# A change to a kernel

A Trainium2 kernel in raw Bass. Each change is traced through the code before it is run; then its result is given, and at the end why.

## The inputs

From the reference program:

~~~python
D_MODEL = 1024
BATCH = 1
SEQ = 1024
DEPTH = 1
PLE_DIM = 256
ATTN_HEADS = 8
ATTN_KV_HEADS = 2
ATTN_HEAD_DIM = 64
ATTN_GROUPS = ATTN_HEADS // ATTN_KV_HEADS
WINDOW = 128
ATTN_BLOCK = 128
ROPE_THETA = 10000.0
DN_HEADS = 4
DN_HEAD_DIM = 128
DN_CONV = 4
DN_CHUNK = 64
D_FF = 4 * D_MODEL
EPS = 1e-6
ATTN_Q = ATTN_HEADS * ATTN_HEAD_DIM
ATTN_KV = ATTN_KV_HEADS * ATTN_HEAD_DIM
DN_W = DN_HEADS * DN_HEAD_DIM
MIX_WIDTH = ATTN_Q + DN_W
SPLIT_SIZES = (ATTN_Q, ATTN_KV, ATTN_KV, DN_W, DN_W, DN_W, DN_W, DN_HEADS, DN_HEADS)
D_IN = sum(SPLIT_SIZES)
CONV_CH = 3 * DN_W
D_MIX = D_MODEL
POOL_WINDOWS = (2, 4, 8, 16)
POOL_GROUPS = len(POOL_WINDOWS)
POOL_CH = 64
POOL_WIDTH = POOL_GROUPS * POOL_CH
MAX_WIN = max(POOL_WINDOWS)
HGRN_WIDTH = D_MIX - POOL_WIDTH
HGRN_HEAD_DIM = 128
HGRN_HEADS = HGRN_WIDTH // HGRN_HEAD_DIM
CHUNK = 64
D_FF_2 = 4 * D_MODEL
RMS_EPS = 1e-5
IN_WIDTH = POOL_WIDTH + 4 * HGRN_WIDTH
_drawn_inputs = setup_inputs
def setup_inputs(seed=0):
    out = dict(first_inputs(seed))
    for name, value in second_inputs(seed + 1).items():
        if name != "x":
            out[name + "_2"] = value
    return out
def setup_inputs(seed=0):
    import zlib
    import numpy as np
    out = dict(_drawn_inputs(seed))
    spreads = {}
    factors = {'norm_mix': 3.431,
     'dn_norm': 5.731,
     'sinks': 64.0,
     'norm_mlp': 8.507,
     'norm_ple': 200.0,
     'p': 6.068,
     'w_ple_gate': 8.0,
     'w_ple_proj': 6.09}
    for name, (base, spread) in spreads.items():
        noise = np.random.default_rng([zlib.crc32(name.encode()), seed]).standard_normal(out[name].shape)
        drawn = base * np.exp(spread * noise) if base else spread * noise
        out[name] = __import__('jax').numpy.asarray(drawn.astype(out[name].dtype))
    for name, factor in factors.items():
        out[name] = (out[name] * factor).astype(out[name].dtype)
    return out
~~~

## The kernel

This version passes the check below. Parts that the changes do not touch are left out, as marked.

~~~python
from contextlib import ExitStack
import numpy as np
import concourse.bass as bass
from concourse import mybir
F32 = mybir.dt.float32
F32R = mybir.dt.float32r
I32 = mybir.dt.int32
ACT = mybir.ActivationFunctionType
ALU = mybir.AluOpType
AX_X = mybir.AxisListType.X
P = 128
SEQ = 1024
D = 1024
KT = D // P
HALF = 512
HD = 64
QH, KVH = 8, 2
# ... lines 18 to 48 left out
USES_OUT = 2 * KT - 1
# ... lines 50 to 55 left out
V_MLP2 = V_WO2 + USES_OUT
SM = 32
C_IDENT, C_ONES, C_TRI, C_DECAY, C_SMALL = 0, P, 2 * P, 3 * P, 4 * P
C_ROWS = C_SMALL + 6 * SM
C_POOLT = C_ROWS + 3 + 64
C_POOLW = C_POOLT + 2 * 16
C_EPS = C_POOLW + 2
CONSTS = C_EPS + 6
# ... lines 64 to 69 left out
P_SCALE = P_SINK + QH
# ... lines 71 to 73 left out
E_1, E_128, E_2, E_ONE, E_ZERO = range(5)
def constants():
# ... lines 76 to 98 left out
    c[:, C_EPS + E_1] = EPS1
    c[:, C_EPS + E_128] = P * EPS1
    c[:, C_EPS + E_2] = EPS2
    c[:, C_EPS + E_ONE] = 1.0
# ... lines 103 to 106 left out
    half = HD // 2
    inv = (1.0 / (np.float32(10000.0) ** (np.arange(half, dtype=np.float32) * np.float32(2.0 / HD)))).astype(np.float32)
# ... lines 109 to 113 left out
def build(nc, w_stream, w_up, w_down, x_t, p_t, params, pool_w, consts, att_masks, rope_cos, rope_sin, h_spill, h_ops,
          out_t):
    ctx = ExitStack()
    with ctx:
# ... lines 118 to 129 left out
        out_sq = place("out_sq", [P, KT, SEQ], F32, x_at)
# ... lines 131 to 139 left out
        r_tok = place("r_tok", [P, SEQ])
        tmp = place("tmp", [P, 2, SEQ])
        cst = place("cst", [P, CONSTS])
# ... lines 143 to 147 left out
        w_sum = place("w_sum", [P, HALF])
# ... lines 149 to 151 left out
        mix = work
        A = [res[:, n, :] for n in range(KT)]
        B = [work[:, KT + n, :] for n in range(KT)]
        pairs = ctx.enter_context(nc.psum_tensor("pairs", [P, 2, SEQ], F32))
        mid = ctx.enter_context(nc.psum_tensor("mid", [P, 4, HALF], F32))
        mid01 = mid[:, 0:2, :].rearrange("p a b -> p (a b)")
# ... lines 158 to 164 stand in the diff
        def fours(t, first):
            return t[:, first:first + 2, :].rearrange("p a (b n) -> p (a b) n", b=2)
        LEFT, RIGHT = slice(0, HALF), slice(HALF, SEQ)
        T1_HI, T1_LO = fours(work_r, 4), fours(work_r, 6)
        T2_HI, T2_LO = fours(work_r, 8), fours(work_r, 10)
        T3_HI, T3_LO = fours(work_r, 0), fours(work_r, 2)
        T4_HI, T4_LO = x_hi[:, 0:4, RIGHT], x_lo[:, 0:4, RIGHT]
        UP_X = {1: (x_hi[:, 0:4, LEFT], x_lo[:, 0:4, LEFT]), 2: (x_hi[:, 4:8, LEFT], x_lo[:, 4:8, LEFT]),
                3: (x_hi[:, 4:8, RIGHT], x_lo[:, 4:8, RIGHT]), 4: (T4_HI, T4_LO), 5: (T1_HI, T1_LO),
                6: (T2_HI, T2_LO), 7: (T3_HI, T3_LO)}
        OP_A, OP_B, OP_C = (T3_HI, T3_LO), UP_X[2], (T2_HI, T2_LO)
        DOWN_X = (OP_A, OP_B, OP_C, OP_A, OP_B, OP_A, OP_C)
        H_RAW = (out_sq[:, 0:4, LEFT], x_lo_raw[:, 0:4, LEFT])
        W_RAW = (fours(work, 4), fours(work, 6), out_sq[:, 4:8, RIGHT], x_lo_raw[:, 4:8, RIGHT])
        S1_DOWN = x_lo_raw[:, 0:4, RIGHT]
        def half_tiles(t, first):
# ... lines 181 to 186 stand in the diff
            return mid[:, g % 8, :] if g % 8 < 4 else pairs[:, (g % 8 // 2 + v0) % 2, (g % 2) * HALF:(g % 2 + 1) * HALF]
        DOWN_ADDS = (2, 1, 1, 2, 1, 2, 1)
        def added(b, c, q, m):
            return (b * DCH + c) * 40 + 4 * sum(DOWN_ADDS[:q]) + (m + 1) * DOWN_ADDS[q]
        def up_raw(u0, z):
            return w_raw[:, (u0 + z // 2) % 2, (z % 2) * HALF:(z % 2 + 1) * HALF]
# ... lines 193 to 197 left out
        def half_slot(w, u0, g):
            n = slot_index(g) ^ (2 * (u0 % 2))
            return w[:, n // 2, (n % 2) * HALF:(n % 2 + 1) * HALF]
# ... lines 201 to 220 left out
        PROJ_HI, PROJ_LO = x_hi[:, 0:2, RIGHT], x_hi[:, 2:4, RIGHT]
# ... lines 222 to 225 left out
        HEAD0 = (B[6], B[3], mix[:, KT - 1, :], B[5])
# ... lines 227 to 230 left out
        QUARTER = SEQ // 4
        norm_sums, norm_log, norm_rows = mid[:, 1, 0:QUARTER], tmp[:, 1, 0:QUARTER], mid[:, :, 0:QUARTER]
        LN1, INV1, LN2 = (B[4][:, n * QUARTER:(n + 1) * QUARTER] for n in range(3))
# ... lines 234 to 245 left out
        T_C, PAIRS_C = B[4][:, HALF:HALF + CH * SM], B[6][:, HALF:HALF + CH * SM]
        T_64, Y_64 = B[4][0:64, 0:HALF], B[6][64:P, 0:HALF]
# ... lines 248 to 254 left out
        ident = cst[:, C_IDENT:C_IDENT + P]
        ones = cst[:, C_ONES:C_ONES + P]
        tri = cst[:, C_TRI:C_TRI + P]
        decay_bias = cst[:, C_DECAY:C_DECAY + P]
        def const(n):
            return cst[:, C_SMALL + n * SM:C_SMALL + (n + 1) * SM]
# ... lines 261 to 270 left out
        def later(ap, w, j):
            first = (0, 3 * w, 5 * w)[j]
            return ap.rearrange("p (m t) -> p m t", t=6 * w)[:, :, first:first + (3 - j) * w]
        def row_mask(z):
            return cst[:, C_ROWS + z:C_ROWS + z + 1]
        def own(first, n):
            return cst[:, C_ROWS + first:C_ROWS + first + n].bitcast(I32)
        def eps(n):
            return cst[:, C_EPS + n:C_EPS + n + 1]
# ... lines 280 to 292 left out
        def from_banks(first_bank, banks, first, n, rows=slice(0, P)):
# ... lines 294 to 297 left out
        def sem(name):
            return ctx.enter_context(nc.semaphore(name))
        w_loaded = [sem("w_loaded0"), sem("w_loaded1")]
        idle_set = sem("idle_set")
        w_hi_done = sem("w_hi_done")
        w_split = sem("w_split")
        unit_started = sem("unit_started")
# ... lines 305 to 310 left out
        sq_done = sem("sq_done")
        acc_done = sem("acc_done")
        norm_psum = sem("norm_psum")
        ln_done = sem("ln_done")
        r_ready = sem("r_ready")
# ... lines 316 to 351 left out
        def _(sp):
            sp.dma_start(state[:, 0:2, :].rearrange("p a b -> p (a b)"), w_stream[0][:, 0:KT * SM]).then_inc(w_loaded[0], 16)
            sp.dma_start(par[:, :], params).then_inc(params_in, 16)
            for j in range(KT):
# ... lines 356 to 360 left out
                elif j == 3:
                    sp.dma_start(cst[:, :], consts).then_inc(consts_in, 16)
            sp.wait_ge(w_split, 2)
            sp.dma_start(w_raw[:, 1, :], w_stream[3]).then_inc(w_loaded[1], 16)
            def units(first, last):
                with sp.Fori(first // 2, last // 2) as i:
                    for k in range(2):
                        unit = w_stream[bass.ds(i * 2 + k, 1), :, :].rearrange("a p n -> (a p) n")
                        sp.wait_ge(w_split, i * 2 - 1 + k)
                        sp.dma_start(w_raw[:, k, :], unit).then_inc(w_loaded[k], 16)
            def mlp(b, u0, prefetch):
                def load_up(i, z):
                    unit = w_up[b, 2 * (i - 1) + z // 2]
                    sp.dma_start(up_raw(u0, z), unit[:, (z % 2) * HALF:(z % 2 + 1) * HALF]).then_inc(quad_in[z], 16)
# ... lines 375 to 403 left out
                sp.wait_ge(w_split, u0 + 1)
                load_up(1, A11)
                load_up(1, A12)
                sp.wait_ge(w_split, u0 + 2)
# ... lines 408 to 473 left out
            sp.wait_ge(w_split, UNITS - 2)
            sp.dma_start(w_raw[:, 0, :], w_stream[UNITS - 1]).then_inc(w_loaded[0], 16)
            mlp(1, U_MLP2, ())
            for n, half in enumerate((RIGHT, LEFT)):
                for j in range(KT):
                    sp.wait_ge(s["out_ready"], n * KT + j + 1)
                    sp.dma_start(out_t[:, j, half], res[:, j, half]).then_inc(s["out_stored"], 16)
            sp.wait_ge(s["out_stored"], 16 * 2 * KT)
        @block.gpsimd
        def _(pool):
            PIECES = [slice(n * QUARTER, (n + 1) * QUARTER) for n in range(4)]
            def split(slot, loaded, started, n):
                pool.wait_ge(w_loaded[slot], loaded)
                pool.wait_ge(unit_started, started)
# ... lines 488 to 490 left out
                ins.then_inc(w_hi_done, 1)
                pool.wait_ge(w_hi_done, n)
                for part in PIECES:
                    ins = nc.gpsimd.tensor_tensor(w_lo[:, slot, part], w_raw[:, slot, part], w_hi[:, slot, part], ALU.subtract)
                ins.then_inc(w_split, 1)
# ... lines 496 to 501 left out
            def proj_lo():
                pool.wait_ge(w_hi_done, U_PROJ)
# ... lines 504 to 507 left out
                ins.then_inc(w_split, 1)
# ... lines 509 to 521 left out
            pool.wait_ge(w_hi_done, U_PROJ + 1)
            for part in PIECES:
                ins = nc.gpsimd.tensor_tensor(w_lo[:, slot, part], w_raw[:, slot, part], w_hi[:, slot, part], ALU.subtract)
            ins.then_inc(w_split, 1)
# ... lines 526 to 529 left out
        def _(pe):
            def mm(out, w, x, start, stop):
                return nc.tensor.matmul(out, w, x, start=start, stop=stop)
            def product(unit, use, slot, pair, kts, col, stride, hi, lo, first=True, x_count=None, full=pair_full):
                part_of_product(unit, use, slot, pair, range(kts), kts, col, stride, hi, lo, first, x_count, full=full)
            def part_of_product(unit, use, slot, pair, some, kts, col, stride, hi, lo, first=True, x_count=None,
                                passes=(0, 1, 2), enter=0, full=pair_full, final=2, early=False):
                for kt in some:
                    if kt == enter and first and 0 in passes:
                        if early:
                            pe.wait_ge(w_hi_done, unit)
                        else:
                            pe.wait_ge(w_split, unit + 1)
                    if early and kt == enter and 2 in passes:
                        pe.wait_ge(w_split, unit + 1)
                    if kt == 0 and 0 in passes and (not isinstance(use, int) or use >= 3):
                        pe.wait_ge(evacuated, use - 1)
                    if x_count is not None:
                        pe.wait_ge(x_ready, x_count + kt)
                    a = kt * stride + col
                    whi, wlo = w_hi[:, slot, a:a + P], w_lo[:, slot, a:a + P]
                    for n in passes:
                        w, x = ((whi, hi), (whi, lo), (wlo, hi))[n]
                        for b in range(2):
                            ins = mm(pairs[:, pair, b * HALF:(b + 1) * HALF], w, x[kt][:, b * HALF:(b + 1) * HALF],
                                     kt == 0 and n == 0, kt == kts - 1 and n == final)
                            if first and kt == enter and n == 0 and b == 0:
                                ins.then_inc(unit_started, 1)
                    if kt == kts - 1 and final in passes:
                        ins.then_inc(full, 1)
                return ins
            X_HI = [x_hi[:, n, :] for n in range(KT)]
            X_LO = [x_lo[:, n, :] for n in range(KT)]
            def proj(unit, use, parity_unit, parity_use, x_count=None, full=pair_full):
                product(unit, use, parity_unit % 2, parity_use % 2, KT, 0, P, X_HI, X_LO, x_count=x_count, full=full)
            def next_head(u0, v0, h, steps, passes=(0, 1, 2)):
                for step in steps:
                    k, kt = divmod(step, KT)
                    part_of_product(u0 + h * 4 + 4 + k, v0 + h * 4 + 4 + k, (u0 + k) % 2, (v0 + k) % 2, [kt], KT, 0, P,
                                    X_HI, X_LO, passes=passes)
            HELD = 4 * KT - 3
            def output_part(u0, v0, x_count, steps, passes=(0, 1, 2)):
                for step in steps:
                    for n in range(7 * step // 4, 7 * (step + 1) // 4):
                        m, kt = divmod(n, KT - 1)
                        part_of_product(u0 + m, v0 + m, (u0 + m) % 2, (v0 + m) % 2, [kt], KT - 1 if m < KT - 1 else KT,
                                        0, P, X_HI, X_LO, x_count=x_count if m == 0 and 0 in passes else None,
                                        passes=passes)
# ... lines 578 to 580 left out
            def output_late_low(u0, v0, x_count, step):
                for n in range(7 * step // 4, 7 * (step + 1) // 4):
                    m, place_ = divmod(n, KT - 1)
                    for kt, p in LATE_LOW[place_]:
                        part_of_product(u0 + m, v0 + m, (u0 + m) % 2, (v0 + m) % 2, [kt], KT - 1 if m < KT - 1 else KT,
                                        0, P, X_HI, X_LO, x_count=x_count if m == 0 and p == 0 else None, passes=(p,),
                                        early=True)
            def output_rest(u0, v0, x_count):
                pe.wait_ge(x_ready, x_count + KT - 1)
                unit, hi, lo = u0 + KT, X_HI[KT - 1], X_LO[KT - 1]
                part_of_product(unit, v0 + KT - 1, unit % 2, (v0 + KT - 1) % 2, [KT - 1], KT, (KT - 1) * P, 0, X_HI, X_LO,
                                enter=KT - 1)
                for m in range(KT - 1):
                    use = v0 + KT + m
                    part_of_product(unit, use, unit % 2, use % 2, [0], 1, m * P, 0, [hi], [lo], first=False)
            def sum_rows(out2, src, sem_out):
                for b in range(2):
                    ins = mm(out2[:, b * HALF:(b + 1) * HALF], ones, src[:, b * HALF:(b + 1) * HALF], True, True)
                ins.then_inc(sem_out, 1)
            def quarter_sums(bank, src, sem_out, first=0):
                for q in range(4):
                    ins = mm(mid[32 * q:32 * q + 32, bank, first:first + QUARTER], ones[:, 0:32],
                             src[:, q * QUARTER:(q + 1) * QUARTER], True, True)
                ins.then_inc(sem_out, 1)
            def quarter_rows(first, src, sem_out):
                for q in range(4):
                    ins = mm(mid[:, q, first:first + QUARTER], ones[32 * q:32 * q + 1, :], src[32 * q:32 * q + 1, 0:QUARTER],
                             True, True)
                ins.then_inc(sem_out, 1)
            def square_sum(n, j, sq):
                pe.wait_ge(sq_done, n * KT + j + 1)
                for q in range(4):
                    ins = mm(norm_sums[32 * q:32 * q + 32, :], ones[:, 0:32], sq[:, q * QUARTER:(q + 1) * QUARTER],
                             j == 0, j == KT - 1)
                ins.then_inc(acc_done, 1)
            def log_rows(n):
                pe.wait_ge(ln_done, factors(n))
                for q in range(4):
                    ins = mm(norm_rows[:, q, :], ones[32 * q:32 * q + 1, :], norm_log[32 * q:32 * q + 1, :], True, True)
# ... lines 620 to 625 left out
            def high_first(unit, use, t, x_count, full=pair_full):
                if t < KT:
                    pe.wait_ge(hi_done, x_count + t)
                    part_of_product(unit, use, unit % 2, use % 2, [t], KT, 0, P, X_HI, X_LO, passes=(0, 2), full=full, final=1)
                if t >= X_LAG:
                    pe.wait_ge(x_ready, x_count + t - X_LAG)
                    part_of_product(unit, use, unit % 2, use % 2, [t - X_LAG], KT, 0, P, X_HI, X_LO, passes=(1,), full=full,
                                    final=1)
            def proj_with_norm(unit, use, n, squares, x_count, full=pair_full):
                for t in range(KT + X_LAG):
                    high_first(unit, use, t, x_count, full)
                    if t in (1, 4):
                        for j in range(0 if t == 1 else 4, 4 if t == 1 else KT):
                            square_sum(n, j, squares[j])
                    elif t == KT - 1:
                        log_rows(n)
# ... lines 642 to 655 stand in the diff
                    pe.wait_ge(s["part_hi"], b * STEPS + g + 1)
                    whi, wlo = half_slot(w_hi, u0, g), half_slot(w_lo, u0, g)
                    hi, lo = x
                    out = bank(g, v0)
                    cols = [slice(j * P, (j + 1) * P) for j in range(4)]
                    if not lo_last:
                        for j in range(4):
                            if lo_ready is not None:
                                pe.wait_ge(*lo_ready(j))
                            mm(out, whi[:, cols[j]], hi[:, j, :], j == 0, False)
                            mm(out, whi[:, cols[j]], lo[:, j, :], False, False)
                        pe.wait_ge(s["part_lo"], b * STEPS + g + 1)
                        for j in range(4):
                            ins = mm(out, wlo[:, cols[j]], hi[:, j, :], False, j == 3)
                    else:
                        for j in range(4):
                            pe.wait_ge(*hi_ready(j))
                            mm(out, whi[:, cols[j]], hi[:, j, :], j == 0, False)
                        pe.wait_ge(s["part_lo"], b * STEPS + g + 1)
                        for j in range(4):
                            mm(out, wlo[:, cols[j]], hi[:, j, :], False, False)
                        for j in range(4):
                            pe.wait_ge(*lo_ready(j))
                            ins = mm(out, whi[:, cols[j]], lo[:, j, :], False, j == 3)
                    ins.then_inc(s["step_done"], 1)
                proj_with_norm(u0, v0, norm, [mix[:, j, :] for j in OUT_ORDER], split * KT + 1, full=s["up_full"])
                proj(u0 + 1, v0 + 1, u0 + 1, v0 + 1, full=s["up_full"])
                def bank_read(g):
                    old = g - 8
                    if g == 0:
                        pe.wait_ge(r_ready, factor_ready(norm))
# ... lines 687 to 705 left out
                for c in range(DCH):
                    for q in range(7):
                        o = 7 * c + q
                        for m in range(4):
                            hi_ready = lo_ready = None
                            lo_last = m == 0 and (c, q) in ((0, 0), (DCH - 1, 6))
                            if m == 0:
                                hi_ready = lambda j: (s["h_hi"], (b * 7 * DCH + o) * 4 + j + 1)
                                lo_ready = lambda j: (s["h_lo"], (b * 7 * DCH + o) * 4 + j + 1)
                            bank_read(step_index(c, q, m))
# ... lines 716 to 724 stand in the diff
                if kt == 0:
                    pe.wait_ge(w_split, 1)
                pe.wait_ge(x_in[kt], 16)
                for q in range(4):
                    ins = mm(mid[SM * q:SM * (q + 1), 2, QUARTER:2 * QUARTER], gate_w[:, kt, :],
                             res[:, kt, q * QUARTER:(q + 1) * QUARTER], kt == 0, kt == KT - 1)
                    if kt == 0 and q == 0:
# ... lines 732 to 747 stand in the diff
                    part_of_product(2, 2, 0, 1, [kt - LAG], KT, 0, P, X_HI, X_LO, enter=KT - LAG)
                if kt == KT:
                    log_rows(0)
            pe.wait_ge(evacuated, 1)
            pe.wait_ge(r_ready, 1)
# ... lines 753 to 760 left out
            mm(mid[:, 0, 256:288], tri, small[:, 32:64], True, True).then_inc(s["gcum_psum"], 1)
            att_unit(5)
            att_unit(6)
            def scores(n):
# ... lines 765 to 767 left out
                for j in range(GRP):
                    for kv in range(KVH):
                        rows, bank = slice(kv * HD, kv * HD + HD), 2 * kv + j // 2
                        ins = mm(mid[:, bank, (j % 2) * 256:(j % 2) * 256 + 256], A[j][rows, n * P:(n + 1) * P],
                                 A[4][rows, k0:k0 + 2 * P], True, True)
                ins.then_inc(s["s_psum"], 1)
            def probs_transposed(i):
                n, kv = divmod(i, KVH)
# ... lines 776 to 780 left out
                for kb in range(2):
                    for j in range(GRP):
                        ins = nc.tensor.transpose(pairs[:, 1, kb * HALF + j * P:kb * HALF + (j + 1) * P],
                                                  att_probs(i)[:, j, kb * P:(kb + 1) * P], ident)
                ins.then_inc(s["pt_psum"], 1)
            def values(n):
                pe.wait_ge(s["pt_ready"], KVH * (n + 1))
                for kb in range(2):
                    for kv in range(KVH):
                        v0 = (max(n - 1, 0) + kb) * P + kv * HD
                        ins = mm(pairs[kv * HD:kv * HD + HD, 1, 0:HALF], B[7][:, v0:v0 + HD],
                                 B[kv][:, kb * HALF:(kb + 1) * HALF], kb == 0, kb == 1)
                ins.then_inc(s["o_psum"], 1)
            def head0(steps):
                for step in steps:
# ... lines 796 to 798 left out
                    part_of_product(U_DN + k, V_DN + k, (U_DN + k) % 2, 0, [kt], KT, 0, P, X_HI, X_LO)
# ... lines 800 to 806 left out
            for n in range(CH):
# ... lines 808 to 810 left out
                probs_transposed(KVH * n)
                head0(att_fill(n, 1))
                probs_transposed(KVH * n + 1)
# ... lines 814 to 819 left out
            def dn_out_rows(h, half):
                if half == 0:
# ... lines 822 to 825 left out
                for b in range(2):
                    q = 2 * half + b
                    ins = mm(mid[:, b, half * QUARTER:(half + 1) * QUARTER], ones[32 * q:32 * q + 1, :],
                             tmp[32 * q:32 * q + 1, 0, 0:QUARTER], True, True)
                ins.then_inc(s["o_sum_psum"], 1)
            def dn_head(h):
                last = h == DN_H - 1
                def fill(*steps, passes=(0, 1, 2)):
                    if last:
                        output_part(U_WO, V_WO, KT + 1, steps, passes)
                        return
                    for step in steps:
                        k, kt = divmod(step, KT)
                        n = 4 * (h + 1) + k
                        ins = part_of_product(U_DN + n, V_DN + n, (U_DN + k) % 2, (V_DN + k) % 2, [kt], KT, 0, P, X_HI, X_LO,
                                              passes=passes)
                        if h == DN_H - 2 and k == 3 and kt < KT - 1 and 2 in passes:
# ... lines 843 to 895 left out
                def block_products(first_bank, banks, first, wanted, n, sem_out):
# ... lines 897 to 937 left out
                for c in range(CH):
                    cs = slice(c * P, (c + 1) * P)
                    if c:
                        pe.wait_ge(s["state_new"], bump(h, CH - 1, c))
                        mm(mid[:, 2, 0:P], A[6][:, cs], state[:, c % 2, :], True, True).then_inc(s["scan_psum"], 1)
# ... lines 943 to 949 left out
                    if c < CH - 1:
                        mm(mid[:, 2, P:2 * P], B[0][:, cs], state[:, 3, :], True, True).then_inc(s["scan_psum"], 1)
# ... lines 952 to 971 left out
            def first_proj(m):
                use, pair = V_PROJ + m, (V_PROJ + m) % 2
                if m == 0:
                    pe.wait_ge(w_split, U_PROJ + 1)
# ... lines 976 to 981 left out
                for n in range(2):
                    for k, (w, x) in enumerate(((PROJ_HI, P_HI), (PROJ_HI, P_LO), (PROJ_LO, P_HI))):
                        for b in range(2):
                            ins = mm(pairs[:, pair, b * HALF:(b + 1) * HALF], w[:, n, cols],
                                     x[:, n, b * HALF:(b + 1) * HALF], n == 0 and k == 0, n == 1 and k == 2)
                            if m == n == k == b == 0:
                                ins.then_inc(unit_started, 1)
# ... lines 989 to 1042 left out
            def pool_mix():
                pe.wait_ge(s["pool_w_in"], 16)
                pe.wait_ge(s["two_act"], 4)
                for j in range(2):
                    pe.wait_ge(s["pool_step"], POOL_STEPS[j])
                    for b in range(2):
                        ins = mm(mid[:, 2 * j + b, :], pool_w_sb[:, j * P:(j + 1) * P], B[6 + j][:, b * HALF:(b + 1) * HALF],
# ... lines 1050 to 1055 left out
            def hg_head(h):
                last = h == HG_H - 1
                def fill(first, end):
                    for step in range(first, end):
# ... lines 1060 to 1064 left out
                        ins = part_of_product(U_HG + n, V_HG + n, (U_HG + n) % 2, (V_HG + n) % 2, [kt], KT, 0, P, X_HI, X_LO)
                        if last and k == 1 and kt < KT - 1:
                            ins.then_inc(s["x_used"], 1)
                def tile_products(bank, first, n, w, x):
                    for c in range(CH):
                        for d in range(4):
                            k0, q0 = c * P + d * SM, (4 * c + d) * n
                            ins = mm(mid[SM * d:SM * (d + 1), bank, first + c * n:first + (c + 1) * n], w[:, k0:k0 + SM],
# ... lines 1073 to 1108 left out
                for c in range(CH):
                    for d in range(3):
                        k0, q0 = c * P + d * SM, c * 192 + (0, 96, 160)[d]
                        ins = mm(mid23[SM * d:SM * (d + 1), k0 + SM:(c + 1) * P], HG_K[2][:, k0:k0 + SM],
# ... lines 1113 to 1116 left out
                for c in range(CH - 1):
                    ins = mm(mid01[:, c * P:(c + 1) * P], B[1][:, c * P:(c + 1) * P], B[0][:, c * P:(c + 1) * P],
# ... lines 1119 to 1123 left out
                for c in range(CH):
                    cs = slice(c * P, (c + 1) * P)
                    if c:
                        pe.wait_ge(s["hstate"], bump(h, CH - 1, c))
                        mm(mid23[:, cs], hg_state(h)[:, cs], B[3][:, cs], True, False)
                    ins = mm(mid23[:, cs], B[0][:, cs], B[2][:, cs], c == 0, True)
# ... lines 1130 to 1132 left out
                quarter_sums(0, tmp[:, 0, :], s["hsum_psum"])
                fill(places[4], places[5])
                if last:
                    hg_rows(h)
                    fill(places[5], 48)
            for h in range(HG_H):
# ... lines 1139 to 1147 stand in the diff
            def a(out, in_, func, sem_out, **kw):
                return nc.scalar.activation(out, in_, func, **kw).then_inc(sem_out, 1)
            def norm_ln(n, e):
                act.wait_ge(acc_done, (n + 1) * KT)
                a(norm_log, norm_sums, ACT.Ln, ln_done, scale=1.0 / D, bias=eps(e))
            def norm_exp(n):
                act.wait_ge(norm_psum, factors(n))
                a(r_tok.rearrange("p (q t) -> p q t", q=4), norm_rows, ACT.Exp, r_ready, scale=-0.5)
            def gain_hi(gain, j):
                a(x_hi[:, j, :], res[:, j, :], ACT.Identity, hi_done, scale=par[:, gain + j:gain + j + 1])
            nc.scalar.preload_act_table_set("natural_log_exp_and_others")
            act.wait_ge(params_in, 16)
            for j in range(KT):
                act.wait_ge(x_in[j], 16)
                gain_hi(G_MIX, j)
                if j == 0:
                    act.wait_ge(w_loaded[1], 16)
                    a(w_hi[:, 1, :], w_raw[:, 1, :], ACT.Copy, w_hi_done)
                a(mix[:, j, :], res[:, j, :], ACT.Square, sq_done)
# ... lines 1167 to 1171 left out
            act.dma_start(B[2][:, 0:HALF], att_masks).then_inc(s["masks_in"], 16)
# ... lines 1173 to 1181 left out
            a(small[:, 128:160], small[:, 128:160], ACT.Exp, s["gate_act"], scale=-1.0)
            act.wait_ge(s["gate_act"], 1)
            a(small[:, 128:160], small[:, 128:160], ACT.Ln, s["gate_act"], bias=eps(E_ONE))
            a(stat[:, 0:DN_H], par[:, P_ALOG:P_ALOG + DN_H], ACT.Exp, s["gate_act"])
# ... lines 1186 to 1194 left out
            def exps(i):
                st = 16 + 24 * (i % 3)
                sc = att_probs(i)
                for j in range(GRP):
                    act.wait_ge(s["s_masked"], GRP * i + j + 1)
                    a(sc[:, j, :], sc[:, j, :], ACT.Exp, s["s_exp"], scale=-1.0, bias=stat[:, st + j:st + j + 1],
                      accum_out=stat[:, st + 4 + j:st + 5 + j])
                act.wait_ge(s["s_bias"], i + 1)
                a(stat[:, st + 8:st + 12], stat[:, st + 8:st + 12], ACT.Exp, s["s_exp"])
            def probs_t(i):
                n, kv = divmod(i, KVH)
                act.wait_ge(s["pt_psum"], i + 1)
                if n >= 1:
                    act.wait_ge(s["o_psum"], n)
                a(B[kv], pairs[:, 1, :], ACT.Copy, s["pt_ready"])
            def block_out(n):
                act.wait_ge(s["o_psum"], n + 1)
                a(mix[:, 0:GRP, n * P:(n + 1) * P], pairs[:, 1, 0:HALF].rearrange("p (j q) -> p j q", j=GRP),
                  ACT.Copy, s["att_out"])
            def dn_silu(h, n):
                act.wait_ge(s["conv"], bump(h, 12, 4 * n + 4))
                a(A[n], conv_out(h)[n], ACT.Silu, s["silu"])
                act.wait_ge(s["silu"], bump(h, 4, n + 1))
                a(conv_out(h)[n], A[n], ACT.Square, s["dn_act"])
# ... lines 1219 to 1226 stand in the diff
            nc.scalar.preload_act_table_set("silu_and_others")
            probs_t(KVH * CH - 2)
            act.wait_ge(s["s_psum"], CH)
            dn_silu(0, 0)
            probs_t(KVH * CH - 1)
# ... lines 1232 to 1238 left out
            def dn_mix_hi(*tiles_):
                for j in tiles_:
                    act.wait_ge(s["x_used"], j + 1)
                    a(x_hi[:, j, :], mix[:, j, :], ACT.Copy, hi_done)
# ... lines 1243 to 1245 left out
            def dn_out_norm(h):
                sums = tmp[:, 0, 0:QUARTER]
                act.wait_ge(s["o_sum_psum"], bump(h, 3, 1))
                a(sums, mid[:, 2, 0:QUARTER], ACT.Ln, s["o_act"], scale=1.0 / P, bias=eps(E_1))
                act.wait_ge(s["o_act"], bump(h, 3, 2))
                a(sums, sums, ACT.Exp, s["o_act"], scale=-0.5)
            def dn_head(h):
# ... lines 1253 to 1262 left out
                sums = [conv_out(h)[1][:, n * QUARTER:(n + 1) * QUARTER] for n in range(2)]
                act.wait_ge(s["ssum_psum"], bump(h, 4, 2))
                for n in range(2):
                    a(sums[n], mid[:, 3, n * QUARTER:(n + 1) * QUARTER], ACT.Ln, s["dn_act"], scale=(float(P), 1.0)[n],
                      bias=eps((E_128, E_1)[n]))
                for n in range(2):
                    act.wait_ge(s["dn_act"], bump(h, 6, 3 + n))
                    a(sums[n], sums[n], ACT.Exp, s["dn_act"], scale=-0.5)
                if last:
                    dn_mix_hi(4, 5)
                    act.wait_ge(s["o_step"], 1 + bump(h, 2, 0))
                    a(x_hi[:, KT - 2, :], mix[:, KT - 2, :], ACT.Copy, hi_done)
                act.wait_ge(s["g_psum"], bump(h, 1, 1))
                a(A[4], mid23, ACT.Exp, s["dn_exp"])
                a(CHUNK_GAIN, chunks(mid23)[:, :, P - 1], ACT.Exp, s["dn_exp"])
                act.wait_ge(s["dn_arg"], bump(h, 2, 1))
                a(stat[:, 8:16], stat[:, 8:16], ACT.Exp, s["dn_exp"])
                act.wait_ge(s["dn_arg"], bump(h, 2, 2))
                a(B[1], B[1], ACT.Exp, s["dn_exp"])
                if last:
                    for j in range(KT - 1):
                        act.wait_ge(x_ready, KT + j + 1)
                        act.dma_start(mix[:, j, :], x_t[:, j, :]).then_inc(x_in[j], 16)
# ... lines 1286 to 1300 left out
                for d in (0, 2):
                    rows = slice(SM * d, SM * (d + 1))
                    a(in_banks(TT, 2, P)[rows, :, :, SM * (d + 1):SM * (d + 2)], from_banks(2, 2, 8 * SM, SM, rows), ACT.Copy,
# ... lines 1304 to 1314 left out
            def split_last(n, v_out, done, count, gain):
                act.wait_ge(s[done], count)
                a(x_hi[:, KT - 1, :], mix[:, KT - 1, :], ACT.Copy, hi_done)
# ... lines 1318 to 1326 left out
            def mlp(b, u0, v0, n, e, gain, before, halfway, next_weights, ending):
                g0 = b * STEPS
                def t_base(p):
                    for j in range(4):
                        dst, half = (h_out[4 + j], RIGHT) if p == 7 else (h_out[j], LEFT)
# ... lines 1332 to 1336 left out
                def part_hi(g):
# ... lines 1338 to 1349 left out
                    if g < 2:
                        act.wait_ge(unit_started, u0 + 2)
# ... lines 1352 to 1489 left out
            a(R1.rearrange("p (q t) -> p q t", q=4), norm_rows, ACT.Exp, s["two_act"], scale=-0.5)
# ... lines 1491 to 1493 left out
            def hg_decay(h):
# ... lines 1495 to 1499 left out
                a(A[5], A[5], ACT.Exp, s["hz"], scale=-1.0)
                act.wait_ge(s["hz"], bump(h, 3, 2))
                a(A[5], A[5], ACT.Ln, s["hz"], bias=eps(E_ONE))
            def hg_key(h):
                act.wait_ge(s["hk_arg"], bump(h, 2, 2))
                a(A[5], A[5], ACT.Exp, s["h_exp"])
# ... lines 1506 to 1508 left out
            def hg_head(h):
                last = h == HG_H - 1
                def exps(n):
                    act.wait_ge(s["hd"], bump(h, 12, 4 * n + 1))
                    a(HG_K[n], HG_K[n], ACT.Exp, s["he"])
                    act.wait_ge(s["hd"], bump(h, 12, 4 * n + 4))
                    a(HG_Q[n], HG_Q[n], ACT.Exp, s["he"])
                def mix_hi_used(*tiles_):
                    if last:
                        for j in tiles_:
                            act.wait_ge(s["x_used"], KT + j)
                            a(x_hi[:, j, :], mix[:, j, :], ACT.Copy, hi_done)
# ... lines 1521 to 1528 left out
                a(HG_Q0, B[4].rearrange("p (m z) -> p m z", z=2)[:, :, 1], ACT.Exp, s["he"])
                exps(0)
                act.wait_ge(s["hb"], bump(h, CH, CH))
                act.wait_ge(s["hstate"], bump(h, CH - 1, 0))
                a(B[5], A[4], ACT.Exp, s["h_exp"])
                mix_hi_used(0, 1)
                exps(1)
                mix_hi_used(2)
                act.wait_ge(s["hkd_arg"], bump(h, 1, 1))
                a(B[4][:, 0:KEPT], B[4][:, 0:KEPT], ACT.Exp, s["h_exp"])
# ... lines 1539 to 1547 left out
                exps(2)
                act.wait_ge(s["vk_psum"], bump(h, 2, 2))
                a(B[1][:, 0:KEPT], mid23[:, 0:KEPT], ACT.Copy, s["h_copy"])
                if last:
                    act.dma_start(HG_RES7, h_spill[:, KT - 1, :]).then_inc(x_in[KT - 1], 16)
                    for j in range(KT - 1):
                        act.wait_ge(x_ready, 5 * KT + j + 1)
                        act.dma_start(mix[:, j, :], h_spill[:, j, :]).then_inc(x_in[j], 16)
# ... lines 1556 to 1559 left out
                for d in range(3):
                    tokens = slice(SM * (d + 1), P)
# ... lines 1562 to 1571 left out
                sums = tmp[:, 0, 0:QUARTER]
                act.wait_ge(s["hsum_psum"], bump(h, 2, 1))
                a(sums, mid[:, 0, 0:QUARTER], ACT.Ln, s["ho_act"], scale=1.0 / P, bias=eps(E_2))
                act.wait_ge(s["ho_act"], bump(h, 3, 2))
                a(sums, sums, ACT.Exp, s["ho_act"], scale=-0.5)
            hg_decay(0)
            for j in range(2):
                act.wait_ge(s["pool_psum"], j + 1)
                a(mix[:, j, :], mid01 if j == 0 else mid23, ACT.Copy, s["pool_out"],
                  scale=par[:, P_SCALE + j:P_SCALE + j + 1])
            hg_key(0)
            for h in range(HG_H):
                hg_head(h)
            split_last(5, V_WO2, "hg_o_step", 2 * HG_H + 1, G_MLP2)
# ... lines 1586 to 1599 stand in the diff
                m = g - step_index(DCH - 1, 5, 0)
                if m == 0:
                    act.wait_ge(s["u2_added"], 24)
                    act.wait_ge(s["h_lo"], 2 * 28 * DCH)
                if m < 4:
                    final(4, m)
                    out_square(m, slice(0, SEQ))
                elif m == 4:
                    act.wait_ge(s["part_lo"], STEPS + step_index(DCH - 1, 5, 3) + 1)
                    for k in range(4):
                        final(5, k)
                        out_square(4 + k, RIGHT)
                elif m == 5:
                    act.wait_ge(s["step_done"], STEPS + step_index(DCH - 1, 4, 3) + 1)
                    for k in range(2):
                        final(6, k)
                        out_square(4 + k, LEFT)
                    out_log(0)
                elif m == 6:
                    out_r(0)
                    final(6, 2)
                    out_square(6, LEFT)
                else:
                    final(6, 3)
                    out_square(7, LEFT)
            mlp(1, U_MLP2, V_MLP2, 5, E_2, G_MLP2, lambda: None, lambda n: None, lambda n: None, out_norm)
# ... lines 1626 to 1628 left out
        def _(dve):
# ... lines 1630 to 1635 left out
            def take(use, parity, dst):
                dve.wait_ge(pair_full, use + 1)
                tt(dst, pairs[:, parity % 2, :], r_tok[:, :], ALU.mult, evacuated)
# ... lines 1639 to 1645 left out
            tt(gate_w, gate_w, along(par[:, G_MIX:G_MIX + KT], SM), ALU.mult, w_split)
            for j in range(KT):
                gain_lo(G_MIX, j, j)
                if j == 0:
                    dve.wait_ge(w_hi_done, 1)
                    tt(w_lo[:, 1, :], w_raw[:, 1, :], w_hi[:, 1, :], ALU.subtract, w_split)
# ... lines 1652 to 1668 left out
            dve.wait_ge(r_ready, 1)
            dve.wait_ge(pair_full, 1)
            for q in range(4):
                rows, tokens = slice(SM * q, SM * (q + 1)), slice(q * QUARTER, (q + 1) * QUARTER)
                ins = nc.vector.tensor_tensor(tmp[rows, 0, 0:QUARTER], mid[rows, 2, QUARTER:2 * QUARTER], r_tok[rows, tokens],
# ... lines 1674 to 1767 left out
            dve.wait_ge(s["pt_psum"], CH * KVH)
# ... lines 1769 to 1795 left out
            def dn_head(h):
# ... lines 1797 to 1844 left out
                def scale(k):
# ... lines 1846 to 1915 left out
                for d in range(2):
                    rows = slice(SM * d, SM * (d + 1))
# ... lines 1918 to 1970 left out
            def out_half(j, half):
                nc.vector.scalar_tensor_tensor(res[:, j, half], res[:, j, half], par[:, G_FIN2 + j:G_FIN2 + j + 1],
                                               r_tok[:, half], ALU.mult, ALU.mult).then_inc(s["out_ready"], 1)
            def mlp(b, u0, v0, norm, gain, p_lo):
# ... lines 1975 to 2102 left out
                def add_u2(m, tile_, half):
                    tt(res[:, tile_, half], res[:, tile_, half], quad[m], ALU.add, s["u2_added"])
                def down_step(c, q, m):
# ... lines 2106 to 2108 left out
                    c11, c12, c21, c22 = res[:, m, LEFT], res[:, m, RIGHT], res[:, 4 + m, LEFT], res[:, 4 + m, RIGHT]
# ... lines 2110 to 2127 left out
                    if last and q == 3:
                        dve.wait_ge(s["down_add"], added(b, c, q, m))
                        add_u2(m, m, RIGHT)
                        add_u2(m, 4 + m, LEFT)
                    elif last and q == 4:
                        add_u2(m, 4 + m, RIGHT)
                def first_y(k):
                    n, half, dst = ((1, RIGHT, H22), (0, LEFT, H11), (0, RIGHT, H12), (1, LEFT, H21))[k]
                    relu_r(0, k, pairs[:, (v0 + n) % 2, half], dst)
# ... lines 2137 to 2146 left out
                dve.wait_ge(r_ready, factor_ready(norm))
# ... lines 2148 to 2157 left out
                    up_step(1 + g // 7, g % 7)
                    if g in range(LAST_PAIR + 2, LAST_PAIR + 6):
                        h_lo(0, g - LAST_PAIR - 2)
                    if g == U_STEPS - 1:
                        for o, j in down_pieces(0):
                            h_lo(o, j)
# ... lines 2164 to 2170 stand in the diff
                    if d == 0:
                        h_sums(NPAIR - 1)
                    elif d == 1:
                        h_last_sum(NPAIR - 1)
                    if d < D_STEPS - 1:
# ... lines 2176 to 2192 left out
            for m in range(KT):
# ... lines 2194 to 2198 left out
                nc.vector.tensor_copy(PROJ[m], pairs[:, (V_PROJ + m) % 2, :]).then_inc(evacuated, 1)
            ple_lo(KT - 1)
            dve.wait_ge(r_ready, 3)
# ... lines 2202 to 2234 left out
            tt(LN2, mid[:, 1, 0:QUARTER], INV1, ALU.mult, s["two_step"])
            dve.wait_ge(s["two_act"], 3)
            tt(LN2, LN2, LN1, ALU.add, s["two_step"])
            dve.wait_ge(r_ready, 4)
# ... lines 2239 to 2245 left out
            lo_, hi_ = slice(0, 64), slice(64, P)
            for j in range(2):
                dve.wait_ge(evacuated, V_POOL + j + 1)
                src = B[j]
                for n in range(2 + 2 * j):
                    w = 1 << n
                    last = n == 1 + 2 * j
                    rows = hi_ if last else slice(0, P)
                    dst = B[2 + n]
                    steps[0] += 1
                    nc.vector.tensor_copy(dst[rows, 0:w], src[rows, 0:w]).then_inc(s["pool_step"], 1)
                    step(dst[rows, w:], src[rows, w:], src[rows, :SEQ - w], ALU.add)
                    prev, src = src, dst
                for rows, wsum in ((lo_, prev), (hi_, src)):
                    steps[0] += 1
                    nc.vector.scalar_tensor_tensor(B[6 + j][rows, 16:], wsum[rows, 16:],
                                                   cst[rows, C_POOLW + j:C_POOLW + j + 1], B[j][rows, 16:],
                                                   ALU.mult, ALU.subtract).then_inc(s["pool_step"], 1)
                    step(wsum[rows, 0:16], wsum[rows, 0:16], cst[rows, C_POOLT + 16 * j:C_POOLT + 16 * (j + 1)], ALU.mult)
                    step(B[6 + j][rows, 0:16], wsum[rows, 0:16], B[j][rows, 0:16], ALU.subtract)
# ... lines 2266 to 2295 left out
            def hg_head(h):
# ... lines 2297 to 2414 left out
                for c in range(1, CH - 1):
                    cs, ns = slice(c * P, (c + 1) * P), slice((c + 1) * P, (c + 2) * P)
# ... lines 2417 to 2433 left out
                    partials(4, 5, 6)
            hg_prologue(0)
            for h in range(HG_H):
                hg_head(h)
            dve.wait_ge(normed, KT)
            residual_out(V_WO2, 5, G_MLP2, 6, HG_RES7, 3)
# ... lines 2440 to 2446 stand in the diff
    x = {k: np.asarray(v) for k, v in inputs.items()}
    def tiles(a):
        return a.reshape(-1, P, a.shape[-1]).transpose(1, 0, 2)
    def unit(w, cols):
        return tiles(w[:, cols]).reshape(P, 1024)
    def span(start, n=P):
# ... lines 2453 to 2456 left out
    gates = np.zeros((P, D), w.dtype)
    for kt in range(KT):
# ... lines 2459 to 2463 left out
    rows = np.concatenate(head_pairs + [span(512, 512)])
    def out_units(w):
        return [unit(w, span(P * m)) for m in range(KT)] + [w[(KT - 1) * P:]]
    units += out_units(x["w_o"][0][rows])
# ... lines 2468 to 2476 left out
    units += [tiles(x["w_ple_proj"][0][:, HALF * q:HALF * (q + 1)]).reshape(P, 1024) for q in range(2)]
# ... lines 2478 to 2521 left out
    aps["h_ops"] = nc.dram_tensor("h_ops", (7, P, NPAIR, HALF), F32, kind="Internal").ap()
# ... lines 2523 to 2525 left out
def kernel(**inputs):
# ... lines 2527 to 2531 left out
    return np.ascontiguousarray(o.transpose(2, 1, 0).reshape(1, SEQ, D))
~~~

## The check

Each version is built for the chip and then run in the instruction-level simulator with its race detector on. The run must end, and the outputs must be finite and agree with the reference within bounds. A version can fail by a data race, a semaphore race, a deadlock, NaN or inf, wrong values, a read of memory that it has not written, or a refusal by the build. The simulator fills memory that was never written with NaN and refuses most reads of bytes that still belong to an earlier tile. The race detector takes semaphore waits and drains, with what follows from them, as order. Queue order serves between TensorE's matmuls and transposes, except in the row-tile case below; on another engine it does not order a compute instruction's write after an earlier compute instruction's read, whatever the distance. It also counts as data races, when nothing orders them, two engines on one PSUM bank and 32-partition quadrant, reads included; two matmuls from different row tiles of one tiling mode into one bank and quadrant; and two Pool instructions in which different Q7 cores both read or both write the same 16 partitions, the cores being counted from each operand's start partition. A wait on an engine's compute instruction covers its earlier compute instructions. Most reads of SBUF or PSUM bytes last written under another tensor's name are refused, padding included.

## Change 1, to the kernel above

~~~diff
--- before.py
+++ after.py
@@ -158,7 +158,7 @@
         mid23 = mid[:, 2:4, :].rearrange("p a b -> p (a b)")
         def att_probs(i):
             return (A[6], A[7], A[5], mix[:, 4, :])[i % 4].rearrange("p (j k) -> p j k", j=GRP)
-        ATT_PARTS = 3
+        ATT_PARTS, COPY_FIRST = 3, (0, 5)
         ATT_PLACES = [(n, part) for n in range(CH) for part in range(ATT_PARTS) if (n, part) != (5, 0)] + [(CH - 1, 2)]
         def att_fill(n, part):
             return [KT + k for k, place_ in enumerate(ATT_PLACES) if place_ == (n, part)]
@@ -181,6 +181,7 @@
             return [t[:, first + k // 2, (k % 2) * HALF:(k % 2 + 1) * HALF] for k in range(8 if first else 4)]
         quad = half_tiles(tmp, 0)
         h_out = half_tiles(work, 12)
+        LATER_ROWS = [pairs[:, V_MLP2 % 2, 0:P], *(mid[:, q, 0:P] for q in range(1, 4))]
         H11, H21, H22, H12 = h_out[0], h_out[1], h_out[2], h_out[7]
         OP_OUT = {1: H11, 2: H21, 3: H22, 4: h_out[3], 5: h_out[4], 6: h_out[5], 7: h_out[6]}
         def bank(g, v0):
@@ -642,14 +643,14 @@
             def out_sums(first, tiles_, n):
                 for j in tiles_:
                     pe.wait_ge(sq_done, 6 * KT + (j + 1 if j < 4 else 4 * n + j + 1))
-                    for q in (first, first + 1):
-                        ins = mm(norm_sums[32 * q:32 * q + 32, :], ones[:, 0:32], out_sq[:, j, q * QUARTER:(q + 1) * QUARTER],
+                    for q in range(4):
+                        ins = mm(mid[32 * q:32 * q + 32, 1, 0:P], ones[:, 0:32], out_sq[:, j, first + q * P:first + (q + 1) * P],
                                  j == 0, j == KT - 1)
                 ins.then_inc(acc_done, 1)
-            def out_rows(first, n):
+            def out_rows(banks, n):
                 pe.wait_ge(ln_done, factors(6) + n)
-                for q in (first, first + 1):
-                    ins = mm(norm_rows[:, q, :], ones[32 * q:32 * q + 1, :], norm_log[32 * q:32 * q + 1, :], True, True)
+                for q in range(4):
+                    ins = mm(banks[q], ones[32 * q:32 * q + 1, :], norm_log[32 * q:32 * q + 1, 0:P], True, True)
                 ins.then_inc(norm_psum, 1)
             def mlp(b, u0, v0, norm, split):
                 def step(g, x, hi_ready, lo_ready, lo_last=False):
@@ -716,9 +717,9 @@
                             step(step_index(c, q, m), DOWN_X[q], hi_ready, lo_ready, lo_last)
                             if b and (c, q, m) == (DCH - 1, 6, 1):
                                 pe.wait_ge(s["down_add"], added(b, c, 5, 0))
-                                out_sums(2, (0, 1, 2, 3, 4, 5, 6, 7), 0)
+                                out_sums(HALF, range(KT), 0)
                             elif b and (c, q, m) == (DCH - 1, 6, 2):
-                                out_rows(2, 0)
+                                out_rows(LATER_ROWS, 0)
             def att_unit(n):
                 proj(n, n, n, n + 1)
             def gate_tile(kt):
@@ -732,16 +733,26 @@
                         ins.then_inc(unit_started, 1)
                 if kt == KT - 1:
                     ins.then_inc(pair_full, 1)
-            LAG, SUMS = 4, 4
+            LAG = 4
+            GATES_AND_SUMS = {1: ((2, 3), ()), 3: ((4, 5), (0, 1, 2, 3)), 5: ((6, 7), (4, 5)), 7: ((), (6, 7))}
+            gate_tile(0)
             for kt in range(KT + LAG):
-                if kt < KT:
-                    gate_tile(kt)
+                if kt == 0:
+                    pe.wait_ge(w_hi_done, 1)
+                    part_of_product(1, 1, 1, 0, [0], KT, 0, P, X_HI, X_LO, first=False, x_count=1, passes=(0, 1))
+                    gate_tile(1)
+                    pe.wait_ge(w_split, 2)
+                    ins = part_of_product(1, 1, 1, 0, [0], KT, 0, P, X_HI, X_LO, first=False, passes=(2,))
+                    ins.then_inc(unit_started, 1)
+                elif kt < KT:
                     part_of_product(1, 1, 1, 0, [kt], KT, 0, P, X_HI, X_LO, x_count=1)
-                if kt == SUMS:
+                gates_, sums_ = GATES_AND_SUMS.get(kt, ((), ()))
+                for j in gates_:
+                    gate_tile(j)
+                if sums_ and sums_[0] == 0:
                     pe.wait_ge(consts_in, 16)
-                if SUMS <= kt < KT:
-                    for j in range(kt if kt > SUMS else 0, kt + 1):
-                        square_sum(0, j, mix[:, j, :])
+                for j in sums_:
+                    square_sum(0, j, mix[:, j, :])
                 if kt == LAG:
                     pe.wait_ge(w_split, 3)
                 if kt >= LAG:
@@ -1139,9 +1150,10 @@
                 hg_head(h)
             output_rest(U_WO2, V_WO2, 5 * KT + 1)
             mlp(1, U_MLP2, V_MLP2, 5, 6)
-            out_sums(0, (0, 1, 2, 3, 4, 5, 6, 7), 1)
+            pe.wait_ge(r_ready, 7)
+            out_sums(0, range(KT), 1)
             pe.wait_ge(s["down_add"], added(1, DCH - 1, 6, 3))
-            out_rows(0, 1)
+            out_rows([mid[:, q, 0:P] for q in range(4)], 1)
         @block.scalar
         def _(act):
             n_sq = [0]
@@ -1219,8 +1231,12 @@
             exps(0)
             exps(1)
             for n in range(CH - 1):
-                exps(KVH * n + 2)
-                probs_t(KVH * n)
+                if n in COPY_FIRST:
+                    probs_t(KVH * n)
+                    exps(KVH * n + 2)
+                else:
+                    exps(KVH * n + 2)
+                    probs_t(KVH * n)
                 probs_t(KVH * n + 1)
                 exps(KVH * n + 3)
                 block_out(n)
@@ -1586,14 +1602,15 @@
             def out_square(j, half):
                 a(out_sq[:, j, half], res[:, j, half], ACT.Square, sq_done)
             def out_log(n):
-                rows = slice(64, P) if n == 0 else slice(0, 64)
                 act.wait_ge(acc_done, 6 * KT + n + 1)
-                a(norm_log[rows, :], norm_sums[rows, :], ACT.Ln, ln_done, scale=1.0 / D,
-                  bias=cst[rows, C_EPS + E_2:C_EPS + E_2 + 1])
+                a(norm_log[:, 0:P], mid[:, 1, 0:P], ACT.Ln, ln_done, scale=1.0 / D, bias=eps(E_2))
             def out_r(n):
-                half, banks = ((RIGHT, slice(2, 4)), (LEFT, slice(0, 2)))[n]
                 act.wait_ge(norm_psum, factors(6) + n)
-                a(r_tok[:, half].rearrange("p (q t) -> p q t", q=2), norm_rows[:, banks, :], ACT.Exp, r_ready, scale=-0.5)
+                if n == 0:
+                    a(r_tok[:, HALF:HALF + P], LATER_ROWS[0], ACT.Exp, r_ready, scale=-0.5)
+                    a(r_tok[:, HALF + P:].rearrange("p (q t) -> p q t", q=3), mid[:, 1:4, 0:P], ACT.Exp, r_ready, scale=-0.5)
+                else:
+                    a(r_tok[:, LEFT].rearrange("p (q t) -> p q t", q=4), mid[:, :, 0:P], ACT.Exp, r_ready, scale=-0.5)
             def out_norm(g):
                 def final(q, m):
                     act.wait_ge(s["down_add"], added(1, DCH - 1, q, m))
@@ -2164,7 +2181,7 @@
                 for d in range(D_STEPS):
                     c, q, m = d // 28, d % 28 // 4, d % 4
                     if b and d == D_STEPS - 1:
-                        dve.wait_ge(r_ready, 6)
+                        dve.wait_ge(r_ready, 7)
                         for j in range(3):
                             out_half(j, RIGHT)
                     down_step(c, q, m)
@@ -2440,7 +2457,7 @@
             mlp(1, U_MLP2, V_MLP2, 5, G_MLP2, lambda n: None)
             for j in range(3, KT):
                 out_half(j, RIGHT)
-            dve.wait_ge(r_ready, 7)
+            dve.wait_ge(r_ready, 8)
             for j in range(KT):
                 out_half(j, LEFT)
 def program(inputs, bacc):
~~~

### Trace

1. Hunks in order.
- `COPY_FIRST = (0, 5)`: a constant for the ACT order at n = 0 and 5.
- `LATER_ROWS`: views of one `pairs` bank and `mid` banks 1 to 3, columns 0:128.
- `out_sums`/`out_rows`: four 128-token quadrants instead of two of 256; target `mid` bank 1, then four banks.
- `mlp` on PE: calls with `HALF` and `LATER_ROWS`.
- First PE loop: gate tiles and square sums regrouped; unit 1's kt = 0 is cut into passes (0, 1) and (2); `unit_started` is raised by hand.
- PE tail: `wait_ge(r_ready, 7)`, sums at 0, rows in `mid` 0 to 3.
- ACT attention loop: `probs_t` before `exps` for two n.
- `out_log`/`out_r`: all partitions, 128 columns; `out_r(0)` becomes two activations.
- DVE waits on `r_ready`: 6 to 7, and 7 to 8.

2. Attention order. At n = 0 ACT now issues `probs_t(0)`, `exps(2)`, `probs_t(1)`, `exps(3)`. Could `probs_t(0)` need `exps(2)`? It waits for `pt_psum` 1, and unit 0's probabilities come from `exps(0)`, already issued. At n = 5, `probs_t(10)` needs `pt_psum` 11 and `o_psum` 5; `exps(10)` and `exps(11)` are behind it, and `block_out(4)` already waited for `o_psum` 5. The DVE order between masking i+2 and normalising i is left out. For odd i, however, `probs_t(2n+1)` always preceded `exps(2n+3)`, so the printed pattern shows no i-needs-i+2 dependence there. `exps` raises only `s_exp` and `probs_t` only `pt_ready`, so each count keeps its meaning. Slots: `exps(12)` uses `att_probs` slot 0 while unit 10 is in slot 2; stat slots are 0 and 1. No overlap is visible.

3. Gate coverage. `gate_tile(0)` runs before the loop, 1 inside kt = 0, then 2,3 after kt = 1; 4,5 after 3; 6,7 after 5. Each tile occurs once, start at 0 and stop at 7. Each waits for its own `x_in[kt]`. `pair_full` must reach 1 by the gates and 2 by unit 1: gate 7 is issued at loop kt = 5, unit 1 ends at kt = 7, so the meanings hold. The gates accumulate in bank 2, columns 256:512. `log_rows(0)`, whose `start=True` clears bank 2's bits, comes at kt = 8, after stop. Sums go to bank 1 and products to `pairs`, so no open group is cleared.

4. Unit 1, kt = 0. `wait_ge(w_hi_done, 1)` comes before passes 0 and 1, which read `w_hi[1]`, `x_hi[0]` and `x_lo[0]`. ACT's `a(w_hi[:, 1, :], ..., w_hi_done)` writes the weight; `x_count=1` gives `x_ready` 1. Pass 2 reads `w_lo[1]` after `w_split` 2, raised by DVE's subtract. `first=False` suppresses both the internal wait and the internal increment. kt = 0 is not KT-1, so the returned instruction carries no other increment, and the manual one is legal. Start is set only at n = 0, so pass 2 adds. Use 1 skips the `evacuated` wait.

5. Can a Pool increment of `w_hi_done` meet PE's wait for 1? The exact start values for Pool's first split are left out. DVE already waits for the same value 1, so Pool's increment has to follow ACT's. If Pool is held by `unit_started` 2, that count now rises only after PE's `w_split` 2 wait, later than PE's wait for 1. If it is held by something after DVE's subtract, ACT's increment still comes first. The later `unit_started` makes no cycle: PE needs `x_in[1]`, `w_hi_done` 1 and `w_split` 2, from SP, ACT and DVE instructions that need nothing from unit 1. Unit 2's `w_split` 3 is awaited only at kt = 4.

6. Square sums: 0 to 3 after kt = 3, 4 and 5 after kt = 5, 6 and 7 after kt = 7. `consts_in` is awaited at kt = 3 because `sums_[0] == 0`. All eight are issued before `log_rows(0)` at kt = 8, so `norm_ln` receives `acc_done` 8.

7. Which product owns the bank of `LATER_ROWS[0]`? `up_step(1 + g // 7, ...)` and the 28 down steps per chunk suggest 105 + 112 steps, the last g = 216; the index line is left out. Then (3,5,0) is g = 209, g % 8 = 1, `mid` 1, which matches the retained `down_add` wait. (3,5,1) and (3,5,2) are `mid` 2 and 3. (3,5,3) has residue 4: `pairs[:, (2 + v0) % 2, 0:HALF]`, exactly `pairs[:, V_MLP2 % 2, ...]`. Steps (3,6,0..2) use residues 5, 6, 7, other banks; (3,6,3) uses `mid` 0.

8. Is DVE finished with that bank before `out_rows(LATER_ROWS, 0)`? The sums wait for `sq_done` up to 48+8. The eighth square follows `final(5, 3)`, which waits for `added(1, 3, 5, 3)`, counting both adds of q = 5. So banks for (5,0) to (5,3) have been read. `ln_done` also orders ACT's read of `mid` 1 before row q = 1 overwrites it. The four row tiles q write four different banks, so the PSUM page's row-tile hazard does not arise. The following step writes `mid` 0, not among them.

9. Values. With first = 512, quadrant q sums tokens 512 + 128q. Row q goes to banks[q]; `out_r(0)` puts the first in `r_tok[:, 512:640]` and `mid[:, 1:4, 0:P]` in 640:1024 as three groups of 128. Token order agrees. `out_log` reads all 128 partitions, and four M = 32 products have written all of them.

10. `norm_log` now covers partitions 0:64 in the first call too; it overlaps `quad[2]` in `tmp`. ACT's branch m == 0 waits for `u2_added` 24: per MLP 8 adds at q = 3 plus 4 at q = 4, twice. The old tenant is consumed. `out_log(1)` rewrites the same rows after `acc_done` of sums issued behind `out_rows(0)` on PE; a wait on that later instruction covers the earlier reads.

11. `r_ready`. Formerly the two output factors were 6 and 7, so the base is 5; now 6 and 7 come from `out_r(0)` and 8 from `out_r(1)`, all on ACT. DVE's 7 and 8 match. PE's wait for 7 precedes the overwrite of `mid` 1, still read by the second activation. The final rows write `mid` 0 after `added(1, 3, 6, 3)`, `mid` 1 after `ln_done`, and `mid` 2 and 3 after `r_ready` 7. Sums in bank 1 may overlap DVE's last read of bank 0, a different bank.

12. Deadlock at the end? `out_r(0)` needs PE rows, which need `out_log(0)`, which follows `final(6, 1)`. DVE waits for 7 only at d = 111, after (6,1) and (6,2). PE's tail wait for 7 comes after step (6,3) is issued. ACT reaches `out_r(0)` before `final(6, 2)`. The chain ends.

13. Weighing: nothing printed breaks. The riskiest new access is the second `out_sums` into all quadrants of `mid` bank 1, closed by `pe.wait_ge(r_ready, 7)`; next is the `pairs` bank, closed by `final(5, 3)` through `sq_done`. Residual doubt lies in the unseen DVE attention order and Pool start values. The forecast is a pass.

Verdict before the run: it passes the check (chance of passing: 87 in 100).

### Result

The version passed the check. It also gave the right result on a Trainium2 chip.

## Why change 1 passed

A near version failed with a data race:

~~~text
PsumBankConflict: PSUM bank conflict (core 0): Activation READ(mid) and the earlier PE WRITE(mid) both use PSUM bank 5, partitions 0-31, and nothing orders them: the earlier instruction is PE instruction #12270 and engine Activation is only synchronized with PE instructions through #12257.
Prior Instruction I-17973 :  PE Matmult wait:S[sq_done]>=49 out=[dt.float32@mid_set+512:[[2048, 32], [1, 128]]] in=[dt.float32@out_sq_51_set:[[8192, 128], [1, 128]], dt.float32@cst_61_set+128:[[811, 128], [1, 32]]] start_tensor_calc=True stop_tensor_calc=False tile_size=(128, 32) tile_position=(0, 0) 
[cut]
~~~

From that version to this one:

~~~diff
--- before.py
+++ after.py
@@ -1151,4 +1151,5 @@
             output_rest(U_WO2, V_WO2, 5 * KT + 1)
             mlp(1, U_MLP2, V_MLP2, 5, 6)
+            pe.wait_ge(r_ready, 7)
             out_sums(0, range(KT), 1)
             pe.wait_ge(s["down_add"], added(1, DCH - 1, 6, 3))
~~~

The easiest place to break is `mid` bank 1 at the end of the second MLP. The first output factor now ends with an activation that reads `mid[:, 1:4, 0:P]`, while the second `out_sums` writes `mid[32 * q:32 * q + 32, 1, 0:P]`. The activation removed from `out_r(0)` read only banks 2 and 3, so the next sums in bank 1 could not meet it. `pe.wait_ge(r_ready, 7)` now holds PE until that read is done: the base is 5, and `out_r(0)` raises 6 and 7.

The near version lacks only this wait. Its message names a PE write at `mid_set+512`, bank 1 of `mid`, with `S[sq_done]>=49`, against an Activation read of bank 5. `pairs` fills four banks, so `mid` bank 1 likely is bank 5. Activation was synchronized with PE through #12257. Step (3,6,3) issues 12 matmuls, so #12257 likely is the last of `out_rows(LATER_ROWS, 0)` and #12270 the first of the second sums. The reader is likely the three-bank activation, as the other reads `pairs`.

The deciding rule, two engines on one bank and quadrant need order, stands in the message and in the Trainium skill's PSUM page, which reports a hardware error and wrong data for such overlaps. The near version on a chip: not run.

The trace in hindsight. Step 11 decided it: "PE's wait for 7 precedes the overwrite of `mid` 1, still read by the second activation". Step 13 names the same access and the same line. 

At least three steps lean on unprinted lines. Step 2 lacks DVE's attention order, step 5 infers Pool's start values from DVE's wait for 1, and step 7 guesses the 105 up steps, though its 209 agrees with the retained wait `added(b, c, 5, 0)`. The pass settles the doubts of steps 2 and 5 for the simulator; the right result on the chip is one more observation, not a proof of order.

To carry over. When a change makes an activation read a PSUM bank that a later matmul group reuses, check that PE's waits cover that read, by its own completion count, that of a later compute instruction on its engine, or what follows from them, not merely the squares issued before it that feed the group.
